# A change to a kernel

A Trainium2 kernel in raw Bass for eight cores. Each change is traced through the code before it is run; then its result is given, and at the end why.

## The inputs

From the reference program:

~~~python
D_MODEL = 1024
BATCH = 1
SEQ = 1024
DEPTH = 1
CHUNK = 64
MIX_WIDTH = D_MODEL
HG_HEADS = 4
HG_DK = 128
HG_DV = 128
HG_WIDTH = HG_HEADS * HG_DV
SW_HEADS = 8
SW_KV_HEADS = 2
SW_GROUP = SW_HEADS // SW_KV_HEADS
SW_HEAD_DIM = 64
SW_WIDTH = SW_HEADS * SW_HEAD_DIM
SW_WINDOW = 128
SW_WIN_CHUNKS = SW_WINDOW // CHUNK
IN_SIZES = (HG_HEADS * HG_DK, HG_HEADS * HG_DK, HG_WIDTH, HG_WIDTH,
            SW_WIDTH, SW_KV_HEADS * SW_HEAD_DIM, SW_KV_HEADS * SW_HEAD_DIM)
IN_OFFS = tuple(int(v) for v in np.cumsum((0,) + IN_SIZES))
IN_COLS = IN_OFFS[-1]
PEER_HEADS = 8
PEER_NKEYS = 128
PEER_NEXP = PEER_NKEYS * PEER_NKEYS
PEER_DKEY = 256
PEER_HALF = PEER_DKEY // 2
PEER_TOPK = 16
PEER_BLOCK = 128
RMS_EPS = 1e-6
kernel_name = "hymba_hgrn2_swa_peer_block"
_drawn_inputs = setup_inputs
def setup_inputs(seed: int = 0) -> dict:
    key = jax.random.key(seed)
    ks = jax.random.split(key, 13)
    f32 = jnp.float32
    nrm = lambda k, shp, sc: jax.random.normal(k, shp, f32) * sc
    return {
        "x": nrm(ks[0], (BATCH, SEQ, D_MODEL), 1.0),
        "norm1_g": 1.0 + nrm(ks[1], (DEPTH, D_MODEL), 0.02),
        "w_in": nrm(ks[2], (DEPTH, D_MODEL, IN_COLS), D_MODEL ** -0.5),
        "hg_lb_logits": nrm(ks[3], (DEPTH + 1, HG_HEADS * HG_DK), 1.0),
        "hg_norm_g": 1.0 + nrm(ks[4], (DEPTH, HG_WIDTH), 0.02),
        "sw_sinks": nrm(ks[5], (DEPTH, SW_HEADS), 0.5),
        "w_out": nrm(ks[6], (DEPTH, MIX_WIDTH, D_MODEL), MIX_WIDTH ** -0.5),
        "norm2_g": 1.0 + nrm(ks[7], (DEPTH, D_MODEL), 0.02),
        "peer_wq": nrm(ks[8], (DEPTH, D_MODEL, PEER_HEADS * PEER_DKEY), D_MODEL ** -0.5),
        "peer_subkeys": nrm(ks[9], (DEPTH, PEER_HEADS, 2, PEER_NKEYS, PEER_HALF), PEER_HALF ** -0.5),
        "peer_u": nrm(ks[10], (DEPTH, PEER_NEXP, D_MODEL), D_MODEL ** -0.5),
        "peer_v": nrm(ks[11], (DEPTH, PEER_NEXP, D_MODEL), PEER_HEADS ** -0.5),
        "final_norm_g": 1.0 + nrm(ks[12], (D_MODEL,), 0.02),
    }
def setup_inputs(seed=0):
    import zlib
    import numpy as np
    out = dict(_drawn_inputs(seed))
    spreads = {}
    factors = {'hg_norm_g': 9.397, 'sw_sinks': 24.164, 'final_norm_g': 24.101, 'norm2_g': 11.208}
    for name, (base, spread) in spreads.items():
        noise = np.random.default_rng([zlib.crc32(name.encode()), seed]).standard_normal(out[name].shape)
        drawn = base * np.exp(spread * noise) if base else spread * noise
        out[name] = __import__('jax').numpy.asarray(drawn.astype(out[name].dtype))
    for name, factor in factors.items():
        out[name] = (out[name] * factor).astype(out[name].dtype)
    return out
~~~

## The kernel

This version passes the check below. Parts that the changes do not touch are left out, as marked.

~~~python
from contextlib import ExitStack
import numpy as np
import concourse.bass as bass
from concourse import mybir
P = 128
F32 = mybir.dt.float32
F32R = mybir.dt.float32r
U32 = mybir.dt.uint32
ALU = mybir.AluOpType
ACT = mybir.ActivationFunctionType
AX_X = mybir.AxisListType.X
NCORES = 8
D = 1024
SEQ = 1024
DC = D // P
PRE = NCORES - 1
HG = 4
HW = HG * P
SW_HEADS, SW_KV, HD, CHUNK = 8, 2, 64, 64
GROUP = SW_HEADS // SW_KV
KV = 2 * SW_KV * HD
WIN = 2 * CHUNK
LEVELS = 7
PH, NKEYS, TOPK = 8, 128, 16
NHK = PH * TOPK
EPS = 1e-6
LOG_FLOOR = 1e-18
ARG_CAP = 80.0
LN_SCALE = 2.0 ** -52
NEG = -3.0e38
PARTS = {"q": (0, HW), "z": (HW, HW), "i": (2 * HW, HW), "gate": (3 * HW, HW),
         "swq": (4 * HW, SW_HEADS * HD), "swkv": (4 * HW + SW_HEADS * HD, KV)}
NORMED = [PRE, 0, 1, PRE - 1] + list(range(2, PRE - 1))
OWN = 0
BATCHES = [slice(0, 1), slice(1, 3), slice(3, 5), slice(5, 1 + PRE)]
def norm_column(j):
    return NORMED.index(j)
def batch_of(column):
    return next(n for n, cols in enumerate(BATCHES) if column < cols.stop)
def shape_constants():
# ... lines 41 to 61 left out
    iota = np.tile(np.arange(TOPK, dtype=np.float32), (P, 1))
# ... lines 63 to 65 left out
    def __init__(self, eng, sem):
        self.eng, self.sem, self.n = eng, sem, 0
    def mark(self, ins):
        self.n += 1
        ins.then_inc(self.sem, 1)
        return self.n
    def until(self, n):
        self.eng.wait_ge(self.sem, n)
    def step(self, ins):
        self.until(self.mark(ins))
def row(ap, width):
    return ap.rearrange("(o n) -> o n", o=1).broadcast_to([P, width])
def inverse_root(nc, s, r, x, tmp):
    s.step(nc.vector.tensor_tensor(tmp, r, r, ALU.mult))
    s.step(nc.vector.tensor_tensor(tmp, tmp, x, ALU.mult))
    s.step(nc.vector.tensor_scalar(tmp, tmp, -0.5, 1.5, ALU.mult, ALU.add))
    s.step(nc.vector.tensor_tensor(r, r, tmp, ALU.mult))
def mixer(nc, a, ident, xown, mixT, wa, wa_lo, wb, wb_lo, quarters, wout, ps, hand):
    with ExitStack() as right, ExitStack() as ctx:
        def sb(name, shape, dt=F32):
            return ctx.enter_context(nc.sbuf_tensor("m_" + name, shape, dt))
        def far(name, shape, dt=F32R):
            return right.enter_context(nc.sbuf_tensor("m_" + name, shape, dt, side="right"))
        def sem(name):
            return ctx.enter_context(nc.semaphore("m_" + name))
        wa_hi = far("wa_hi", [P, 2, DC, HW])
        wb_hi = far("wb_hi", [P, DC, HW])
# ... lines 93 to 101 left out
        stat = sb("stat", [P, 4, 1 + PRE])
# ... lines 103 to 111 left out
        qT, kT = sb("qT", [P, HG, P]), sb("kT", [P, HG, P])
# ... lines 113 to 127 left out
        HALF_OF = {"swq": 0, "q": 1, "swkv": 0, "gate": 1}
        taken = [0]
        def scratch(*shape):
            n = int(np.prod(shape))
            v = wb[:, taken[0]:taken[0] + n]
            taken[0] += n
            assert taken[0] <= DC * HW
            return v.rearrange("p (a b) -> p a b", a=shape[0])
# ... lines 136 to 138 left out
        kvmix = scratch(2, SW_KV * HD)
        def bank(n, k=1, heads=None):
            v = ps[:, n:n + k, :].rearrange("p a b -> p (a b)")
            return v if heads is None else v.rearrange("p (h t) -> p h t", h=heads)
        B_Z, B_I, B_PART, B_BTOT, B_SUF, B_KDV = 0, 1, 2, 3, 4, 5
        B_ZOWN = 3
        B_VOWN, B_CUM, B_KT, B_QT, B_SWQT, B_SWKT = 5, 2, 3, 2, 2, 6
        B_SW = (6, 7)
        B_SQ, B_PT, B_OT, B_LEVELS, B_O, B_ONT, B_OUT = 6, 6, 2, 6, 2, 3, 6
        names = "g1_in xg_in prev_in xown_in tables_in lb_in z0_in z1_in i0_in i1_in swq_in q_in swkv_in gate_in alibi_in level_in xst_in xraw_in"
        L = {n: sem(n) for n in names.split()}
# ... lines 150 to 153 left out
        S = {n: sem(n) for n in names}
# ... lines 155 to 157 left out
        def _(sp):
            def columns_input(j):
                if j > 0:
                    sp.wait_ge(S["xlo"], j)
                sp.dma_start(xraw[:], a["xT"][j]).then_inc(L["xraw_in"], 16)
            def squares_input(k):
                if k > 1:
                    sp.wait_ge(S["ss"], k)
                sp.dma_start(xst[:], a["x"][NORMED[k]]).then_inc(L["xst_in"], 16)
            def half_in(k, part, half):
                cs = slice(half * DC // 2, (half + 1) * DC // 2)
                sp.dma_start(wa[:, k, cs], a["w_" + part][:, cs]).then_inc(L[f"{part}{half}_in"], 16)
            sp.dma_start(xg[:], a["xT"][PRE]).then_inc(L["xg_in"], 16)
            sp.dma_start(g1c[:], a["g1"]).then_inc(L["g1_in"], 16)
            half_in(0, "z", 0)
            columns_input(0)
            for k in range(2):
                sp.dma_start(lb2[:, k, :], row(a["hg_lb_logits"][k], HW)).then_inc(L["lb_in"], 16)
            half_in(0, "z", 1)
            half_in(1, "i", 0)
            sp.dma_start(xown[:], a["x"][PRE]).then_inc(L["xown_in"], 16)
            half_in(1, "i", 1)
            squares_input(1)
            sp.dma_start(ident[:], a["c_ident"]).then_inc(L["tables_in"], 16)
            sp.dma_start(upto[:], a["c_upto"]).then_inc(L["tables_in"], 16)
            sp.dma_start(later[:], a["c_later"]).then_inc(L["tables_in"], 16)
            sp.dma_start(sink[:], row(a["sw_sinks"], SW_HEADS)).then_inc(L["tables_in"], 16)
            sp.dma_start(hgn[:], row(a["hg_norm_g"], HW)).then_inc(L["tables_in"], 16)
            columns_input(1)
            squares_input(2)
            sp.dma_start(stream[0], a["w_swq"]).then_inc(L["swq_in"], 16)
            sp.dma_start(xprev, a["xT_prev"]).then_inc(L["prev_in"], 16)
            columns_input(2)
            sp.dma_start(stream[1], a["w_q"]).then_inc(L["q_in"], 16)
            sp.dma_start(alibi, a["alibi"]).then_inc(L["alibi_in"], 16)
            squares_input(3)
            squares_input(4)
            columns_input(3)
            squares_input(5)
            sp.wait_ge(S["swq_ps"], 1)
            sp.dma_start(stream[0][:, :, 0:KV], a["w_swkv"]).then_inc(L["swkv_in"], 16)
            squares_input(6)
            squares_input(7)
            sp.wait_ge(S["kv_sb"], 1)
            sp.dma_start(level, a["c_level"]).then_inc(L["level_in"], 16)
            columns_input(4)
            sp.wait_ge(S["q_ps"], 1)
            sp.dma_start(stream[1], a["w_gate"]).then_inc(L["gate_in"], 16)
            columns_input(5)
            columns_input(6)
            sp.wait_ge(S["gate_ps"], 1)
            sp.wait_ge(S["oT_ps"], 1)
            sp.dma_start(wout[:], a["w_out"]).then_inc(hand["wout_in"], 16)
            for n in range(4):
                if n == 1:
                    sp.wait_ge(S["pi"], PRE)
                sp.dma_start(quarters[n], a["w_query"][n]).then_inc(hand["wq_in"][n], 16)
        @block.gpsimd
        def _(pool):
            def scale_x(j):
                pool.wait_ge(L["xraw_in"], j * 16 + 16)
                nc.gpsimd.tensor_tensor(xraw[:], xraw[:], g1c[:].unsqueeze(2).broadcast_to([P, DC, P]), ALU.mult).then_inc(S["xs"], 1)
            def rest_of_x(j):
                pool.wait_ge(S["xhi"], j + 1)
                nc.gpsimd.tensor_tensor(xlo[:, j % 2], xraw[:], xhi[:, j % 2].bitcast(F32), ALU.subtract).then_inc(S["xlo"], 1)
            def rest_of_stream(part, rounded):
                for half in range(2):
                    cs = slice(half * DC // 2, (half + 1) * DC // 2)
                    pool.wait_ge(S["wb_hi"], rounded + half + 1)
                    nc.gpsimd.tensor_tensor(stream_lo[1][:, cs], stream[1][:, cs], wb_hi[:, cs].bitcast(F32),
                                            ALU.subtract).then_inc(S[part + "_lo"], 1)
            pool.wait_ge(L["g1_in"], 16)
            for j in range(3):
                scale_x(j)
                rest_of_x(j)
            scale_x(3)
            rest_of_stream("q", 2)
            rest_of_x(3)
            scale_x(4)
            rest_of_x(4)
            rest_of_stream("gate", 4)
            for j in (5, 6):
                scale_x(j)
                rest_of_x(j)
        @block.vector
        def _(dve):
# ... lines 244 to 246 left out
            def inverse_norms(n):
                cols = BATCHES[n]
                dve.wait_ge(S["ss"], cols.stop)
                s.step(v.tensor_scalar(stat[:, 1, cols], stat[:, 0, cols], 1.0 / D, EPS, ALU.mult, ALU.add))
                dve.sem_inc(S["ms"], 1)
                dve.wait_ge(S["rs"], n + 1)
                inverse_root(nc, s, stat[:, 2, cols], stat[:, 1, cols], stat[:, 3, cols])
                dve.sem_inc(S["ready"], 1)
            def rest_of_w(k, half):
                cs = slice(half * DC // 2, (half + 1) * DC // 2)
                dve.wait_ge(S["wa_hi"], 2 * k + half + 1)
                v.tensor_tensor(wa_lo[:, k, cs], wa[:, k, cs], wa_hi[:, k, cs].bitcast(F32), ALU.subtract).then_inc(S["wa_lo"], 1)
            def rest_of_swq():
                for half in range(2):
                    cs = slice(half * DC // 2, (half + 1) * DC // 2)
                    dve.wait_ge(S["wb_hi"], half + 1)
                    v.tensor_tensor(stream_lo[0][:, cs], stream[0][:, cs], wb_hi[:, cs].bitcast(F32), ALU.subtract).then_inc(S["swq_lo"], 1)
            def cap(n):
                dve.wait_ge(S["z_ps"] if n == 0 else S["pz"], max(n, 1))
                col = OWN if n == 0 else norm_column(n - 1)
                v.tensor_scalar(ez[:], bank(B_ZOWN if n == 0 else B_Z), stat[:, 2, col:col + 1], ARG_CAP, ALU.mult, ALU.min).then_inc(S["cap"], 1)
            def keys_and_forget(n):
                dve.wait_ge(S["ex"], n + 1)
                if n == 1:
                    dve.wait_ge(S["kT_ps"], 1)
                    dve.wait_ge(S["b_ps"], 1)
                s.step(v.scalar_tensor_tensor(ff[:], ez[:], 1.0, rz[:], ALU.add, ALU.mult))
                s.step(v.scalar_tensor_tensor(kk[:], ff[:], 2.0, rz[:], ALU.subtract, ALU.mult))
                s.step(v.tensor_tensor(kk[:], kk[:], neg_omlb, ALU.mult))
                s.step(v.tensor_tensor(ff[:], ez[:], kk[:], ALU.mult))
                v.tensor_tensor(ff[:], ff[:], lb, ALU.add).then_inc(S["f"], 1)
            def cap_silu(n):
                dve.wait_ge(S["q_sb" if n == 0 else "gate_sb"], 1)
                e_silu = e_silus[n]
                v.tensor_scalar(e_silu, qg[:, n], -ARG_CAP, -1.0, ALU.max, ALU.mult).then_inc(S["e_silu"], 1)
            def silu(n):
                dve.wait_ge(S["x_silu"], n + 1)
                e_silu = e_silus[n]
                s.step(v.scalar_tensor_tensor(e_silu, e_silu, 1.0, r_silu, ALU.add, ALU.mult))
                s.step(v.scalar_tensor_tensor(e_silu, e_silu, 2.0, r_silu, ALU.subtract, ALU.mult))
                s.step(v.scalar_tensor_tensor(qg[:, n], e_silu, -1.0, qg[:, n], ALU.mult, ALU.mult))
            def decayed_keys(j):
                dve.wait_ge(S["esuf"], j + 1)
                v.tensor_tensor(kd[:], kd[:], kk[:], ALU.mult).then_inc(S["kd"], 1)
            def update_state(j):
                dve.wait_ge(S["kdv_ps"], j + 1)
                for h in range(HG):
                    done = v.scalar_tensor_tensor(state[:, h, :], state[:, h, :], btot[:, h:h + 1],
                                                  bank(B_KDV, 1, HG)[:, h, :], ALU.mult, ALU.add)
                s.step(done)
                dve.sem_inc(S["state"], 1)
            def window_scores():
                dve.wait_ge(L["alibi_in"], 16)
                dve.wait_ge(S["sc_ps"], 1)
                for g in range(SW_KV):
                    hs = slice(g * GROUP, (g + 1) * GROUP)
                    s.step(v.scalar_tensor_tensor(st[:, hs], bank(B_SW[g], 1, GROUP), HD ** -0.5, alibi[:, hs, :], ALU.mult, ALU.add))
                s.step(v.reduce_max(ssum[:, 0, :], st, AX_X))
                s.step(v.tensor_tensor(ssum[:, 0, :], ssum[:, 0, :], sink[:], ALU.max))
                v.tensor_tensor(esink[:], sink[:], ssum[:, 0, :], ALU.subtract)
                v.tensor_tensor(st, st, ssum[:, 0, :].unsqueeze(2).broadcast_to([P, SW_HEADS, WIN]), ALU.subtract).then_inc(S["s"], 1)
            def window_probs():
                dve.wait_ge(S["p"], 1)
                s.step(v.reduce_sum(ssum[:, 0, :], st, AX_X))
                s.step(v.tensor_tensor(ssum[:, 0, :], ssum[:, 0, :], esink[:], ALU.add))
                s.step(v.reciprocal(ssum[:, 1, :], ssum[:, 0, :]))
                v.tensor_tensor(st, st, ssum[:, 1, :].unsqueeze(2).broadcast_to([P, SW_HEADS, WIN]), ALU.mult).then_inc(S["pn"], 1)
# ... lines 314 to 327 left out
            def decayed(h):
                dve.wait_ge(S["E"], h + 1)
                if h == 0:
                    dve.wait_ge(S["qT"], 1)
                    v.tensor_tensor(qb, qT[:], eb[:], ALU.mult)
                s.step(v.tensor_tensor(ke, dec, kT[:, h, :].unsqueeze(1).broadcast_to([P, LEVELS, P]), ALU.mult))
                v.tensor_tensor(dec, dec, qT[:, h, :].unsqueeze(1).broadcast_to([P, LEVELS, P]), ALU.mult).then_inc(S["QK"], 1)
            def weights(h):
                dve.wait_ge(S["hs"], h + 1)
                if h == 0:
                    dve.wait_ge(L["level_in"], 16)
                s.step(v.tensor_tensor(pick, bank(B_LEVELS, 2, LEVELS + 1), level, ALU.mult))
                s.step(v.reduce_sum(attn[:, h, :], pick.rearrange("p l t -> p t l"), AX_X))
                dve.sem_inc(S["at"], 1)
            def outputs():
                dve.wait_ge(S["osq"], HG)
                s.step(v.tensor_scalar(ostat[:, 0, :], ostat[:, 0, :], 1.0 / P, EPS, ALU.mult, ALU.add))
                dve.sem_inc(S["oms"], 1)
                s.step(v.tensor_tensor(oS, bank(B_O, 1, HG), qg[:, 1].rearrange("p (h t) -> p h t", h=HG), ALU.mult))
                dve.wait_ge(S["ors"], 1)
                inverse_root(nc, s, ostat[:, 1, :], ostat[:, 0, :], ostat[:, 2, :])
                v.tensor_tensor(oS, oS, ostat[:, 1, :].unsqueeze(2).broadcast_to([P, HG, P]), ALU.mult).then_inc(S["on"], 1)
# ... lines 350 to 434 left out
        def _(act):
            s = Steps(act, act_steps)
            f = nc.scalar.activation
            def squares(k):
                act.wait_ge(L["xown_in"] if k == 0 else L["xst_in"], max(k, 1) * 16)
                f(bank(B_SQ, 2) if k == 0 else xst[:], xown[:] if k == 0 else xst[:], ACT.Square,
                  accum_out=stat[:, 0, k:k + 1]).then_inc(S["ss"], 1)
            def root(n):
                cols = BATCHES[n]
                act.wait_ge(S["ms"], n + 1)
                s.step(f(stat[:, 2, cols], stat[:, 1, cols], ACT.Ln))
                f(stat[:, 2, cols], stat[:, 2, cols], ACT.Exp, scale=-0.5).then_inc(S["rs"], 1)
            def round_w(k, half):
                cs = slice(half * DC // 2, (half + 1) * DC // 2)
                act.wait_ge(L[f"{'zi'[k]}{half}_in"], 16)
                nc.scalar.copy(wa_hi[:, k, cs], wa[:, k, cs]).then_inc(S["wa_hi"], 1)
            def round_stream(part):
                act.wait_ge(L[part + "_in"], 16)
                if part != "swq":
                    act.wait_ge(S["swq_ps" if part == "q" else "q_ps"], 1)
                for half in range(2):
                    cs = slice(half * DC // 2, (half + 1) * DC // 2)
                    nc.scalar.copy(wb_hi[:, cs], stream[HALF_OF[part]][:, cs]).then_inc(S["wb_hi"], 1)
            def round_x(j):
                act.wait_ge(S["xs"], j + 1)
                if j >= 2:
                    act.wait_ge(S["pi"], j - 1)
                nc.scalar.copy(xhi[:, j % 2], xraw[:]).then_inc(S["xhi"], 1)
            def exps(n):
                act.wait_ge(S["cap"], n + 1)
                s.step(f(ez[:], ez[:], ACT.Exp))
                s.step(f(rz[:], ez[:], ACT.Ln, bias=unit[:], scale=LN_SCALE))
                f(rz[:], rz[:], ACT.Exp, bias=undo[:], scale=-1.0).then_inc(S["ex"], 1)
            def exps_silu(n):
                act.wait_ge(S["e_silu"], n + 1)
                e_silu = e_silus[n]
                s.step(f(e_silu, e_silu, ACT.Exp))
                s.step(f(r_silu, e_silu, ACT.Ln, bias=unit[:], scale=LN_SCALE))
                f(r_silu, r_silu, ACT.Exp, bias=undo[:], scale=-1.0).then_inc(S["x_silu"], 1)
            def log_forget(n):
                act.wait_ge(S["f"], n + 1)
                f(ff[:], ff[:], ACT.Ln, bias=tiny[:]).then_inc(S["logf"], 1)
            def scaled(to, src, made, done):
                act.wait_ge(S["ready"], 1)
                act.wait_ge(S[made], 1)
                f(to, src, ACT.Copy, scale=stat[:, 2, OWN:OWN + 1]).then_inc(S[done], 1)
            def own_kv():
                act.wait_ge(S["prev_ps"], 1)
                own = bank(B_PART)[:, 0:KV]
                before = ps[CHUNK:, B_PART, KV:2 * KV]
                f(swkv[:].rearrange("p n d -> p (n d)"), own, ACT.Copy, scale=stat[:, 2, OWN:OWN + 1])
                f(kvmix[:CHUNK].rearrange("p n d -> p (n d)"), own[:CHUNK], ACT.Copy, scale=stat[:CHUNK, 2, OWN:OWN + 1])
                col = norm_column(PRE - 1)
                act.wait_ge(S["ready"], batch_of(col) + 1)
                f(kvmix[CHUNK:].rearrange("p n d -> p (n d)"), before, ACT.Copy, scale=stat[CHUNK:, 2, col:col + 1]).then_inc(S["kv_sb"], 1)
            def decay_suffix(j):
                act.wait_ge(S["suf_ps"], j + 1)
                if j > 0:
                    act.wait_ge(S["kdv_ps"], j)
                    act.wait_ge(S["state"], j)
                f(kd[:], bank(B_SUF), ACT.Exp)
                f(btot[:], bank(B_BTOT)[:, 0:HG], ACT.Exp).then_inc(S["esuf"], 1)
            def values(j):
                act.wait_ge(S["pi"], j + 1)
                if j > 0:
                    act.wait_ge(S["kdv_ps"], j)
                col = norm_column(j)
                act.wait_ge(S["ready"], batch_of(col) + 1)
                f(vp[:], bank(B_I), ACT.Copy, scale=stat[:, 2, col:col + 1]).then_inc(S["vp"], 1)
            def decays(h):
                act.wait_ge(S["Dl"], h + 1)
                f(dec, dec, ACT.Exp).then_inc(S["E"], 1)
# ... lines 507 to 597 left out
            for h in range(HG):
                f(kd[:, h * P:(h + 1) * P], bank(B_O, 1, HG)[:, h, :], ACT.Square, accum_out=ostat[:, 0, h:h + 1]).then_inc(S["osq"], 1)
            act.wait_ge(S["oms"], 1)
            s.step(f(ostat[:, 1, :], ostat[:, 0, :], ACT.Ln))
            f(ostat[:, 1, :], ostat[:, 1, :], ACT.Exp, scale=-0.5).then_inc(S["ors"], 1)
            act.wait_ge(S["onT_ps"], 1)
            nc.scalar.copy(mixT[:, 0:HG, :], bank(B_ONT, 1, HG)).then_inc(hand["mixed"], 1)
        @block.tensor
        def _(pe):
            mm, tr = nc.tensor.matmul, nc.tensor.transpose
            def three_products(out, x2, w2, halves=None):
                (xh, xl), (wh, wl) = x2, w2
                for c in range(DC):
                    if halves and c % (DC // 2) == 0:
                        pe.wait_ge(halves[0], halves[1] + c // (DC // 2) + 1)
                    for m, (xv, wv) in enumerate(((xh, wh), (xh, wl), (xl, wh))):
                        done = mm(out, xv[:, c, :], wv[:, c, :], start=(c == 0 and m == 0), stop=(c == DC - 1 and m == 2))
                return done
            def project(k, out, done_sem):
                three_products(out, (xo_hi, xo_lo), (wa_hi[:, k], wa_lo[:, k]), (S["wa_lo"], 2 * k)).then_inc(S[done_sem], 1)
            def project_stream(part):
                three_products(bank(B_PART), (xo_hi, xo_lo), (wb_hi, stream_lo[HALF_OF[part]]),
                               (S[part + "_lo"], 0)).then_inc(S[part + "_ps"], 1)
            def forgets_before(j):
                pe.wait_ge(S["xlo"], j + 1)
                if j > 0:
                    pe.wait_ge(S["cap"], j + 1)
                three_products(bank(B_Z), (xhi[:, j % 2], xlo[:, j % 2]), (wa_hi[:, 0], wa_lo[:, 0])).then_inc(S["pz"], 1)
            def values_before(j):
                if j > 0:
                    pe.wait_ge(S["vp"], j)
                three_products(bank(B_I), (xhi[:, j % 2], xlo[:, j % 2]), (wa_hi[:, 1], wa_lo[:, 1])).then_inc(S["pi"], 1)
            def suffix_sums(j):
                pe.wait_ge(S["logf"], j + 2)
                if j == 0:
                    pe.wait_ge(S["kT"], 1)
                else:
                    pe.wait_ge(S["esuf"], j)
                mm(bank(B_SUF), later[:], ff[:], start=True, stop=True)
                for h in range(HG):
                    done = mm(bank(B_BTOT)[:, h:h + 1], ff[:, h * P:(h + 1) * P], ones[:], start=True, stop=True)
                done.then_inc(S["suf_ps"], 1)
# ... lines 640 to 649 left out
            def turned(to, src, done_sem):
                for h in range(HG):
                    done = tr(bank(to, 1, HG)[:, h, :], src[:, h * P:(h + 1) * P], ident[:])
                done.then_inc(S[done_sem], 1)
            def level_scores(h):
                pe.wait_ge(S["QK"], h + 1)
                if h == 0:
                    pe.wait_ge(S["s"], 1)
                else:
                    pe.wait_ge(S["pT"], 1)
                    pe.wait_ge(S["at"], h)
                sc = bank(B_LEVELS, 2, LEVELS + 1)
                for n in range(LEVELS):
                    mm(sc[:, n, :], ke[:, n, :], dec[:, n, :], start=True, stop=True)
                mm(sc[:, LEVELS, :], kT[:, h, :], qT[:, h, :], start=True, stop=True).then_inc(S["hs"], 1)
            def window_keys():
                pe.wait_ge(L["swkv_in"], 16)
                pe.wait_ge(S["swq_sb"], 1)
                for c in range(DC):
                    mm(bank(B_PART)[:, 0:KV], xg[:, c, :], stream[0][:, c, 0:KV], start=(c == 0), stop=(c == DC - 1))
                pe.wait_ge(S["xpg"], 1)
                for c in range(DC):
                    done = mm(ps[CHUNK:, B_PART, KV:2 * KV], xprev[:, c, :], stream[0][:, c, 0:KV], start=(c == 0), stop=(c == DC - 1))
                done.then_inc(S["prev_ps"], 1)
            def window_turned():
                pe.wait_ge(S["kv_sb"], 1)
                pe.wait_ge(S["ss"], 1)
                for i in range(GROUP):
                    tr(bank(B_SWQT, 1, GROUP)[:, i, :], swq[:, i].rearrange("p g d -> p (g d)"), ident[:])
                tr(bank(B_SWKT)[:, P:2 * P], swkv[:, 0], ident[:])
                tr(bank(B_SWKT)[:, 2 * P:3 * P], kvmix[:, 0], ident[:]).then_inc(S["swT_ps"], 1)
# ... lines 681 to 690 left out
            def window_probs_turned():
                pe.wait_ge(S["pn"], 1)
                pe.wait_ge(S["at"], 1)
                for h in range(SW_HEADS):
                    done = tr(bank(B_PT, 2, SW_HEADS)[:, h, :], st[:, h], ident[:])
                done.then_inc(S["pT_ps"], 1)
# ... lines 697 to 706 left out
            def window_half_out(first, end):
                for half, c in [(half, c) for half in range(2) for c in range(HG, DC)][first:end]:
                    mm(bank(B_OUT + half), mixT[:, c, :], wout[:, c, half * HW:(half + 1) * HW], start=(c == HG), stop=False)
# ... lines 710 to 748 left out
            suffix_sums(4)
            pe.wait_ge(S["qT"], 1)
            project_stream("gate")
            level_scores(2)
# ... lines 753 to 760 left out
            suffix_sums(6)
            pe.wait_ge(S["at"], HG)
            pe.wait_ge(S["oT"], 1)
            for h in range(HG):
# ... lines 765 to 772 left out
            done.then_inc(S["O_ps"], 1)
            window_half_out(3, 7)
            pe.wait_ge(S["on"], 1)
            turned(B_ONT, oS.rearrange("p h t -> p (h t)"), "onT_ps")
            window_half_out(7, D // HW * (DC - HG))
def experts(nc, a, ident, xown, mixT, quarters, rings, LATE, wout, ps, hand):
    with ExitStack() as ctx:
        def sb(name, shape, dt=F32):
            return ctx.enter_context(nc.sbuf_tensor("e_" + name, shape, dt))
        def sem(name):
            return ctx.enter_context(nc.semaphore("e_" + name))
        RING, DIAGS, SET = 12, 8, 4
        ON_PE = NHK - 2
        u, vr = [r[:, 0:D] for r in rings], [r[:, D:2 * D] for r in rings]
        skT = sb("skT", [P, 2 * PH, NKEYS])
        grow = sb("grow", [P, D])
        iota = sb("iota", [P, TOPK])
        h2 = sb("h2", [P, D])
        hT = sb("hT", [P, DC, P])
        qT = sb("qT", [P, 2, 2, P])
        ss = sb("ss", [P, PH, 2, NKEYS])
        junk = sb("junk", [P, 2, D])
        diag = sb("diag", [P, DIAGS, P])
        v12, i12f, c12f = (sb(n, [P, 2, TOPK]) for n in ("v12", "i12f", "c12f"))
        i12, c12 = (sb(n, [P, 2, TOPK], U32) for n in ("i12", "c12"))
        cand = sb("cand", [P, TOPK, TOPK])
# ... lines 799 to 802 left out
        rowf, rows = sb("rowf", [P, TOPK]), sb("rows", [P, PH, TOPK], U32)
        gates = sb("gates", [P, PH, TOPK])
        zsum = sb("zsum", [P, 2])
        dots, acts, wts = (sb(n, [P, NHK]) for n in ("dots", "acts", "wts"))
        g2c = sb("g2c", [P, DC])
        sumsq, stat = sb("sumsq", [P, 2, 2]), sb("stat", [P, 5, 2])
        def bank(n, k=1, parts=None):
            v = ps[:, n:n + k, :].rearrange("p a b -> p (a b)")
            return v if parts is None else v.rearrange("p (h t) -> p h t", h=parts)
        B_H, B_Q, B_S, B_Y = 0, 2, 4, 6
        sk_in, g2c_in, g2_in, gf_in, iota_in, out_sem = (sem(n) for n in ("sk_in", "g2c_in", "g2_in", "gf_in", "iota_in", "out_sem"))
        HALVES = [slice(half * HW, (half + 1) * HW) for half in range(2)]
        uv_in = [sem(f"uv_in{n}") for n in range(RING)]
        names = "out_ps x1 ss ms rs h2 xT_ps hT q_ps qT s_ps ss_sb sx gx rows gates dot diag wts vd y fin".split()
        S = {n: sem(n) for n in names}
        act_steps, dve_steps = sem("act_steps"), sem("dve_steps")
        block = ctx.enter_context(nc.Block())
        @block.sync
        def _(sp):
            sp.dma_start(g2c[:], a["g2"]).then_inc(g2c_in, 16)
            sp.dma_start(grow[:], row(a["norm2_g"], D)).then_inc(g2_in, 16)
            sp.dma_start(skT[:], a["subkeysT"]).then_inc(sk_in, 16)
            sp.dma_start(iota[:], a["c_iota"]).then_inc(iota_in, 16)
            sp.wait_ge(S["h2"], 1)
            sp.dma_start(grow[:], row(a["final_norm_g"], D)).then_inc(gf_in, 16)
            for half in range(2):
                sp.wait_ge(S["fin"], half + 1)
                sp.dma_start(a["out"][:, HALVES[half]], h2[:, HALVES[half]]).then_inc(out_sem, 16)
            sp.wait_ge(out_sem, 32)
        @block.gpsimd
        def _(pool):
            def gather(s):
                if s >= RING:
                    pool.wait_ge(S["vd"], s - RING + 1)
                elif s == LATE:
                    pool.wait_ge(S["q_ps"], 2)
                at = rows[:, s // TOPK, s % TOPK:s % TOPK + 1]
                pool.indirect_dma_start(rings[s % RING], None, a["peer_uv"],
                                        bass.IndirectOffsetOnAxis(ap=at, axis=0)).then_inc(uv_in[s % RING], 16)
            for s in range(NHK):
                if s == 0:
                    pool.wait_ge(S["rows"], 1)
                elif s == TOPK // 2:
                    pool.wait_ge(S["rows"], 2)
                elif s % TOPK == 0:
                    pool.wait_ge(S["rows"], s // TOPK + 2)
                gather(s)
        @block.vector
        def _(dve):
            s = Steps(dve, dve_steps)
            v = nc.vector
            def add_to_x(done_sem, half):
                dve.wait_ge(done_sem, half + 1)
                v.tensor_tensor(xown[:, HALVES[half]], xown[:, HALVES[half]], bank(B_Y + half), ALU.add).then_inc(S["x1"], 1)
            def inverse_norm(n):
                total, mean, root, tmp = (stat[:, k, n:n + 1] for k in range(1, 5))
                dve.wait_ge(S["ss"], 2 * n + 2)
                s.step(v.tensor_tensor(total, sumsq[:, n, 0:1], sumsq[:, n, 1:2], ALU.add))
                s.step(v.tensor_scalar(mean, total, 1.0 / D, EPS, ALU.mult, ALU.add))
                dve.sem_inc(S["ms"], 1)
                dve.wait_ge(S["rs"], n + 1)
                inverse_root(nc, s, root, mean, tmp)
                return root
            def first8(pair):
                return [s.mark(v.max(vals[:, 0:8], src)) for src, vals, _ in pair][-1]
            def drop8(pair, width):
                for n, (src, vals, idx) in enumerate(pair):
                    v.max_index(idx[:, 0:8], vals[:, 0:8], src)
                    done = s.mark(v.match_replace(rest[:, n, 0:width], vals[:, 0:8], src, NEG))
                s.until(done)
            def next8(pair, width):
                s.until([s.mark(v.max(vals[:, 8:16], rest[:, n, 0:width])) for n, (_, vals, _) in enumerate(pair)][-1])
            def find8(pair, width):
                s.until([s.mark(v.max_index(idx[:, 8:16], vals[:, 8:16], rest[:, n, 0:width]))
                         for n, (_, vals, idx) in enumerate(pair)][-1])
            def against_best(h):
                s.step(v.tensor_tensor(gates[:, h, :], best[:], best[:, 0:1].broadcast_to([P, TOPK]), ALU.subtract))
                dve.sem_inc(S["sx"], 1)
            def locate(h, lo, hi, n):
# ... lines 882 to 895 left out
                else:
                    s.step(v.scalar_tensor_tensor(rowf[:, ks], e12[:, 0, ks], float(NKEYS), e12[:, 1, ks], ALU.mult, ALU.add))
                    v.tensor_copy(rows[:, h, ks], rowf[:, ks]).then_inc(S["rows"], 1)
            def choose_first():
                for n in range(6):
                    choose(0, n)
                sums = cand[:].rearrange("p m n -> p (m n)")
                s.step(v.max_index(besti[:, 0:8], best[:, 0:8], sums))
                for n in range(6):
                    locate(0, 0, 8, n)
                s.step(v.match_replace(rest[:, 0, :], best[:, 0:8], sums, NEG))
                for n in (7, 8):
                    choose(0, n)
                for n in range(6):
                    locate(0, 8, TOPK, n)
                against_best(0)
                choose(0, 15)
            def choose(h, n):
                keys = [(ss[:, h, c, :], v12[:, c, :], i12[:, c, :]) for c in range(2)]
                sums = [(cand[:].rearrange("p m n -> p (m n)"), best[:], besti[:])]
                if n == 0:
                    dve.wait_ge(S["ss_sb"], h + 1)
                    s.until(first8(keys))
                elif n == 1:
                    drop8(keys, NKEYS)
                elif n == 2:
                    next8(keys, NKEYS)
                elif n == 3:
                    find8(keys, NKEYS)
                elif n == 4:
                    v.tensor_copy(i12f[:], i12[:])
                    s.step(v.tensor_tensor(cand[:], v12[:, 0, :].unsqueeze(2).broadcast_to([P, TOPK, TOPK]),
                                           v12[:, 1, :].unsqueeze(1).broadcast_to([P, TOPK, TOPK]), ALU.add))
                elif n == 5:
                    s.until(first8(sums))
                elif n == 6:
                    drop8(sums, TOPK * TOPK)
                elif n == 7:
                    next8(sums, TOPK * TOPK)
                elif n == 8:
                    find8(sums, TOPK * TOPK)
                elif n == 9:
                    against_best(h)
                    locate(h, 0, TOPK, 0)
                elif n < 15:
                    locate(h, 0, TOPK, n - 9)
                else:
                    dve.wait_ge(S["gx"], h + 1)
                    s.step(v.reduce_sum(zsum[:, 0:1], gates[:, h, :], AX_X))
                    s.step(v.reciprocal(zsum[:, 1:2], zsum[:, 0:1]))
                    v.tensor_scalar(gates[:, h, :], gates[:, h, :], zsum[:, 1:2], None, ALU.mult).then_inc(S["gates"], 1)
            for half in range(2):
                add_to_x(S["out_ps"], half)
            dve.wait_ge(g2c_in, 16)
            for half in range(2):
                cs = slice(half * DC // 2, (half + 1) * DC // 2)
                dve.wait_ge(S["xT_ps"], half + 1)
                v.tensor_tensor(hT[:, cs, :], bank(B_H + half, 1, DC // 2), g2c[:, cs].unsqueeze(2).broadcast_to([P, DC // 2, P]),
                                ALU.mult).then_inc(S["hT"], 1)
            root = inverse_norm(0)
            dve.wait_ge(g2_in, 16)
            v.scalar_tensor_tensor(h2[:], xown[:], root, grow[:], ALU.mult, ALU.mult).then_inc(S["h2"], 1)
            dve.wait_ge(iota_in, 16)
            choose_first()
            for slot in range(NHK):
                h, k = divmod(slot, TOPK)
                dve.wait_ge(uv_in[slot % RING], 16 * (slot // RING) + 16)
                if slot >= 2:
                    dve.wait_ge(S["dot"], slot - 1)
                v.scalar_tensor_tensor(junk[:, slot % 2], u[slot % RING], 1.0, h2[:], ALU.mult, ALU.mult,
                                       accum_out=dots[:, slot:slot + 1]).then_inc(S["dot"], 1)
                if h + 1 < PH and k <= 5:
                    for n in range(3 * k, min(3 * k + 3, 16)):
                        choose(h + 1, n)
            dve.wait_ge(S["wts"], 1)
            for slot in range(ON_PE, NHK):
                s.step(v.scalar_tensor_tensor(xown[:], vr[slot % RING], wts[:, slot:slot + 1], xown[:], ALU.mult, ALU.add))
            for half in range(2):
                add_to_x(S["y"], half)
            root = inverse_norm(1)
            dve.wait_ge(gf_in, 16)
            for cs in HALVES:
                v.scalar_tensor_tensor(h2[:, cs], xown[:, cs], root, grow[:, cs], ALU.mult, ALU.mult).then_inc(S["fin"], 1)
        @block.scalar
        def _(act):
            s = Steps(act, act_steps)
            f = nc.scalar.activation
            def squares(n):
                if n > 0:
                    act.wait_ge(S["dot"], NHK)
                for half, cs in enumerate(HALVES):
                    act.wait_ge(S["x1"], 2 * n + half + 1)
                    f(junk[:, 0, cs], xown[:, cs], ACT.Square, accum_out=sumsq[:, n, half:half + 1]).then_inc(S["ss"], 1)
                act.wait_ge(S["ms"], n + 1)
                s.step(f(stat[:, 3, n:n + 1], stat[:, 2, n:n + 1], ACT.Ln))
                f(stat[:, 3, n:n + 1], stat[:, 3, n:n + 1], ACT.Exp, scale=-0.5).then_inc(S["rs"], 1)
            def queries(h):
                act.wait_ge(S["q_ps"], h + 1)
                if h >= 2:
                    act.wait_ge(S["s_ps"], h - 1)
                nc.scalar.copy(qT[:, h % 2], bank(B_Q + h % 2)[:, 0:2 * P].rearrange("p (n t) -> p n t", n=2)).then_inc(S["qT"], 1)
            def scores(h):
                act.wait_ge(S["h2"], 1)
                act.wait_ge(S["s_ps"], h + 1)
                f(ss[:, h], bank(B_S + h % 2)[:, 0:2 * P].rearrange("p (n t) -> p n t", n=2), ACT.Copy,
                  scale=stat[:, 3, 0:1]).then_inc(S["ss_sb"], 1)
            def exps(h):
                act.wait_ge(S["sx"], h + 1)
                f(gates[:, h, :], gates[:, h, :], ACT.Exp).then_inc(S["gx"], 1)
            squares(0)
            for h in range(2):
                queries(h)
                scores(h)
            exps(0)
            for n in range(NHK // SET):
                h, part = divmod(n, TOPK // SET)
                if part == 0 and h + 2 < PH:
                    queries(h + 2)
                if part == 1 and h + 2 < PH:
                    scores(h + 2)
                if part == 1 and h + 1 < PH:
                    exps(h + 1)
                at = slice(n * SET, (n + 1) * SET)
                act.wait_ge(S["dot"], (n + 1) * SET)
                s.step(f(acts[:, at], dots[:, at], ACT.Gelu))
                if part == 0:
                    act.wait_ge(S["gates"], h + 1)
                for slot in range(n * SET, (n + 1) * SET):
                    k = slot % TOPK
                    done = s.mark(f(wts[:, slot:slot + 1], gates[:, h, k:k + 1], ACT.Copy, scale=acts[:, slot:slot + 1]))
                s.until(done)
                if (n + 1) * SET > ON_PE:
                    act.sem_inc(S["wts"], 1)
                for slot in range(n * SET, min((n + 1) * SET, ON_PE)):
                    if slot >= DIAGS:
                        act.wait_ge(S["vd"], slot - DIAGS + 1)
                    f(diag[:, slot % DIAGS], ident[:], ACT.Copy, scale=wts[:, slot:slot + 1]).then_inc(S["diag"], 1)
            nc.scalar.preload_act_table_set("natural_log_exp_and_others")
            squares(1)
        @block.tensor
        def _(pe):
            mm, tr = nc.tensor.matmul, nc.tensor.transpose
            def queries(h):
                if h % 2 == 0:
                    pe.wait_ge(hand["wq_in"][h // 2], 16)
                if h >= 2:
                    pe.wait_ge(S["qT"], h - 1)
                w = quarters[h // 2]
                for n in range(2):
                    at = (h % 2 * 2 + n) * P
                    for c in range(DC):
                        if h == 0 and n == 0 and c % (DC // 2) == 0:
                            pe.wait_ge(S["hT"], c // (DC // 2) + 1)
                        done = mm(bank(B_Q + h % 2)[:, n * P:(n + 1) * P], w[:, c, at:at + P], hT[:, c, :], start=(c == 0), stop=(c == DC - 1))
                done.then_inc(S["q_ps"], 1)
            def scores(h):
                pe.wait_ge(S["qT"], h + 1)
                if h >= 2:
                    pe.wait_ge(S["ss_sb"], h - 1)
                for n in range(2):
                    done = mm(bank(B_S + h % 2)[:, n * P:(n + 1) * P], qT[:, h % 2, n, :], skT[:, 2 * h + n, :], start=True, stop=True)
                done.then_inc(S["s_ps"], 1)
            pe.wait_ge(hand["mixed"], 1)
            for half in range(2):
                for c in range(HG):
                    done = mm(bank(B_Y + half), mixT[:, c, :], wout[:, c, HALVES[half]], start=False, stop=(c == HG - 1))
                done.then_inc(S["out_ps"], 1)
            for c in range(DC):
                if c % (DC // 2) == 0:
                    pe.wait_ge(S["x1"], c // (DC // 2) + 1)
                done = tr(bank(B_H, 2, DC)[:, c, :], xown[:, c * P:(c + 1) * P], ident[:])
                if (c + 1) % (DC // 2) == 0:
                    done.then_inc(S["xT_ps"], 1)
            queries(0)
            pe.wait_ge(sk_in, 16)
            scores(0)
            queries(1)
            scores(1)
            for n in range(NHK // SET):
                h, part = divmod(n, TOPK // SET)
                if part == 0 and h + 2 < PH:
                    queries(h + 2)
                if part == 1 and h + 2 < PH:
                    scores(h + 2)
                for slot in range(n * SET, min((n + 1) * SET, ON_PE)):
                    pe.wait_ge(S["diag"], slot + 1)
                    for half in range(2):
                        done = mm(bank(B_Y + half), diag[:, slot % DIAGS], vr[slot % RING][:, HALVES[half]],
                                  start=(slot == 0), stop=(slot == ON_PE - 1))
                        if slot == ON_PE - 1:
                            done.then_inc(S["y"], 1)
                    if slot < ON_PE - 1:
                        done.then_inc(S["vd"], 1)
def build(nc, a):
    with ExitStack() as ctx:
        def sb(name, shape, dt=F32):
            return ctx.enter_context(nc.sbuf_tensor(name, shape, dt))
        def sem(name):
            return ctx.enter_context(nc.semaphore(name))
        ident = sb("ident", [P, P])
        xown = sb("xown", [P, D])
        mixT = sb("mixT", [P, DC, P])
        with nc.sbuf_tensor("wa", [P, 2, DC, HW], F32) as wa, nc.sbuf_tensor("wb", [P, 2 * DC * HW], F32) as wb:
            pass
        wa_lo, wb_lo = sb("wa_lo", [P, 2, DC, HW], F32R), sb("wb_lo", [P, 2 * DC * HW], F32R)
        ps = ctx.enter_context(nc.psum_tensor("ps", [P, 8, 512], F32))
        hand = {"mixed": sem("mixed"), "wout_in": sem("wout_in"), "wq_in": [sem(f"wq_in{n}") for n in range(4)]}
        def far(name, shape):
            return nc.sbuf_tensor(name, shape, F32, side="right")
# ... lines 1105 to 1116 left out
    def arr(n):
        return np.ascontiguousarray(inputs[n])
    def parts_first(w):
        return np.ascontiguousarray(w.reshape(DC, P, -1).transpose(1, 0, 2))
    shared, first, alibi = shape_constants()
    w_in, wq = arr("w_in")[0], arr("peer_wq")[0]
    for n, (at, width) in PARTS.items():
# ... lines 1124 to 1135 left out
    before = np.concatenate([np.zeros((PRE, P, D), x.dtype), x], 0)
# ... lines 1137 to 1143 left out
def kernel(**inputs):
# ... lines 1145 to 1148 left out
    a = {name: nc.dram_tensor(name, v.shape, mybir.dt.from_np(v.dtype), kind="ExternalInput").ap()
         for name, v in maps[0].items()}
    a["out"] = nc.dram_tensor("out", (P, D), F32, kind="ExternalOutput").ap()
# ... lines 1152 to 1155 left out
~~~

## The check

Each version is built for the chip and then run in the instruction-level simulator with its race detector on. The run must end, and the outputs must be finite and agree with the reference within bounds. A version can fail by a data race, a semaphore race, a deadlock, NaN or inf, wrong values, a read of memory that it has not written, or a refusal by the build. The simulator fills memory that was never written with NaN and refuses most reads of bytes that still belong to an earlier tile.

## Change 1, to the kernel above

~~~diff
--- before.py
+++ after.py
@@ -76,8 +76,11 @@
 def row(ap, width):
     return ap.rearrange("(o n) -> o n", o=1).broadcast_to([P, width])
 def inverse_root(nc, s, r, x, tmp):
-    s.step(nc.vector.tensor_tensor(tmp, r, r, ALU.mult))
-    s.step(nc.vector.tensor_tensor(tmp, tmp, x, ALU.mult))
+    if r.shape[1] == 1:
+        s.step(nc.vector.scalar_tensor_tensor(tmp, r, r, x, ALU.mult, ALU.mult))
+    else:
+        s.step(nc.vector.tensor_tensor(tmp, r, r, ALU.mult))
+        s.step(nc.vector.tensor_tensor(tmp, tmp, x, ALU.mult))
     s.step(nc.vector.tensor_scalar(tmp, tmp, -0.5, 1.5, ALU.mult, ALU.add))
     s.step(nc.vector.tensor_tensor(r, r, tmp, ALU.mult))
 def mixer(nc, a, ident, xown, mixT, wa, wa_lo, wb, wb_lo, quarters, wout, ps, hand):
@@ -782,7 +785,10 @@
         def sem(name):
             return ctx.enter_context(nc.semaphore("e_" + name))
         RING, DIAGS, SET = 12, 8, 4
+        TAPER = (2, 2, 1, 1, 1, 1)
         ON_PE = NHK - 2
+        sizes = [SET] * ((NHK - sum(TAPER)) // SET) + list(TAPER)
+        GROUPS = [slice(sum(sizes[:n]), sum(sizes[:n + 1])) for n in range(len(sizes))]
         u, vr = [r[:, 0:D] for r in rings], [r[:, D:2 * D] for r in rings]
         skT = sb("skT", [P, 2 * PH, NKEYS])
         grow = sb("grow", [P, D])
@@ -813,7 +819,7 @@
         sk_in, g2c_in, g2_in, gf_in, iota_in, out_sem = (sem(n) for n in ("sk_in", "g2c_in", "g2_in", "gf_in", "iota_in", "out_sem"))
         HALVES = [slice(half * HW, (half + 1) * HW) for half in range(2)]
         uv_in = [sem(f"uv_in{n}") for n in range(RING)]
-        names = "out_ps x1 ss ms rs h2 xT_ps hT q_ps qT s_ps ss_sb sx gx rows gates dot diag wts vd y fin".split()
+        names = "out_ps x1 ss ms rs h2 xT_ps hT q_ps qT s_ps ss_sb sx gx rows gates dot diag wts vd y xf xgf root fin0 fin1".split()
         S = {n: sem(n) for n in names}
         act_steps, dve_steps = sem("act_steps"), sem("dve_steps")
         block = ctx.enter_context(nc.Block())
@@ -826,7 +832,7 @@
             sp.wait_ge(S["h2"], 1)
             sp.dma_start(grow[:], row(a["final_norm_g"], D)).then_inc(gf_in, 16)
             for half in range(2):
-                sp.wait_ge(S["fin"], half + 1)
+                sp.wait_ge(S[f"fin{half}"], 1)
                 sp.dma_start(a["out"][:, HALVES[half]], h2[:, HALVES[half]]).then_inc(out_sem, 16)
             sp.wait_ge(out_sem, 32)
         @block.gpsimd
@@ -847,6 +853,10 @@
                 elif s % TOPK == 0:
                     pool.wait_ge(S["rows"], s // TOPK + 2)
                 gather(s)
+            pool.wait_ge(gf_in, 16)
+            for half, cs in enumerate(HALVES):
+                pool.wait_ge(S["xf"], half + 1)
+                nc.gpsimd.tensor_tensor(h2[:, cs], xown[:, cs], grow[:, cs], ALU.mult).then_inc(S["xgf"], 1)
         @block.vector
         def _(dve):
             s = Steps(dve, dve_steps)
@@ -856,7 +866,7 @@
                 v.tensor_tensor(xown[:, HALVES[half]], xown[:, HALVES[half]], bank(B_Y + half), ALU.add).then_inc(S["x1"], 1)
             def inverse_norm(n):
                 total, mean, root, tmp = (stat[:, k, n:n + 1] for k in range(1, 5))
-                dve.wait_ge(S["ss"], 2 * n + 2)
+                dve.wait_ge(S["ss"], 2 + n)
                 s.step(v.tensor_tensor(total, sumsq[:, n, 0:1], sumsq[:, n, 1:2], ALU.add))
                 s.step(v.tensor_scalar(mean, total, 1.0 / D, EPS, ALU.mult, ALU.add))
                 dve.sem_inc(S["ms"], 1)
@@ -959,6 +969,9 @@
             choose_first()
             for slot in range(NHK):
                 h, k = divmod(slot, TOPK)
+                if slot == NHK - 1:
+                    for half in range(2):
+                        add_to_x(S["y"], half)
                 dve.wait_ge(uv_in[slot % RING], 16 * (slot // RING) + 16)
                 if slot >= 2:
                     dve.wait_ge(S["dot"], slot - 1)
@@ -968,27 +981,38 @@
                     for n in range(3 * k, min(3 * k + 3, 16)):
                         choose(h + 1, n)
             dve.wait_ge(S["wts"], 1)
-            for slot in range(ON_PE, NHK):
-                s.step(v.scalar_tensor_tensor(xown[:], vr[slot % RING], wts[:, slot:slot + 1], xown[:], ALU.mult, ALU.add))
-            for half in range(2):
-                add_to_x(S["y"], half)
+            s.step(v.scalar_tensor_tensor(xown[:], vr[ON_PE % RING], wts[:, ON_PE:ON_PE + 1], xown[:], ALU.mult, ALU.add))
+            dve.wait_ge(S["wts"], 2)
+            for cs in HALVES:
+                v.scalar_tensor_tensor(xown[:, cs], vr[(NHK - 1) % RING][:, cs], wts[:, NHK - 1:NHK], xown[:, cs],
+                                       ALU.mult, ALU.add).then_inc(S["xf"], 1)
+            dve.wait_ge(S["xf"], 2)
+            s.step(v.scalar_tensor_tensor(junk[:, 0, HALVES[1]], xown[:, HALVES[1]], 1.0, xown[:, HALVES[1]], ALU.mult, ALU.mult,
+                                          accum_out=sumsq[:, 1, 1:2]))
             root = inverse_norm(1)
-            dve.wait_ge(gf_in, 16)
-            for cs in HALVES:
-                v.scalar_tensor_tensor(h2[:, cs], xown[:, cs], root, grow[:, cs], ALU.mult, ALU.mult).then_inc(S["fin"], 1)
+            dve.sem_inc(S["root"], 1)
+            dve.wait_ge(S["xgf"], 2)
+            v.tensor_scalar(h2[:, HALVES[1]], h2[:, HALVES[1]], root, None, ALU.mult).then_inc(S["fin1"], 1)
         @block.scalar
         def _(act):
             s = Steps(act, act_steps)
             f = nc.scalar.activation
-            def squares(n):
-                if n > 0:
-                    act.wait_ge(S["dot"], NHK)
-                for half, cs in enumerate(HALVES):
-                    act.wait_ge(S["x1"], 2 * n + half + 1)
-                    f(junk[:, 0, cs], xown[:, cs], ACT.Square, accum_out=sumsq[:, n, half:half + 1]).then_inc(S["ss"], 1)
+            def rough_root(n):
                 act.wait_ge(S["ms"], n + 1)
                 s.step(f(stat[:, 3, n:n + 1], stat[:, 2, n:n + 1], ACT.Ln))
                 f(stat[:, 3, n:n + 1], stat[:, 3, n:n + 1], ACT.Exp, scale=-0.5).then_inc(S["rs"], 1)
+            def first_squares():
+                for half, cs in enumerate(HALVES):
+                    act.wait_ge(S["x1"], half + 1)
+                    f(junk[:, 0, cs], xown[:, cs], ACT.Square, accum_out=sumsq[:, 0, half:half + 1]).then_inc(S["ss"], 1)
+                rough_root(0)
+            def last_squares():
+                act.wait_ge(S["xf"], 1)
+                f(junk[:, 1, HALVES[0]], xown[:, HALVES[0]], ACT.Square, accum_out=sumsq[:, 1, 0:1]).then_inc(S["ss"], 1)
+                rough_root(1)
+                act.wait_ge(S["root"], 1)
+                act.wait_ge(S["xgf"], 1)
+                f(h2[:, HALVES[0]], h2[:, HALVES[0]], ACT.Copy, scale=stat[:, 3, 1:2]).then_inc(S["fin0"], 1)
             def queries(h):
                 act.wait_ge(S["q_ps"], h + 1)
                 if h >= 2:
@@ -1002,36 +1026,35 @@
             def exps(h):
                 act.wait_ge(S["sx"], h + 1)
                 f(gates[:, h, :], gates[:, h, :], ACT.Exp).then_inc(S["gx"], 1)
-            squares(0)
+            first_squares()
             for h in range(2):
                 queries(h)
                 scores(h)
             exps(0)
-            for n in range(NHK // SET):
-                h, part = divmod(n, TOPK // SET)
-                if part == 0 and h + 2 < PH:
+            for at in GROUPS:
+                h, k = divmod(at.start, TOPK)
+                if k == 0 and h + 2 < PH:
                     queries(h + 2)
-                if part == 1 and h + 2 < PH:
+                if k == SET and h + 2 < PH:
                     scores(h + 2)
-                if part == 1 and h + 1 < PH:
+                if k == SET and h + 1 < PH:
                     exps(h + 1)
-                at = slice(n * SET, (n + 1) * SET)
-                act.wait_ge(S["dot"], (n + 1) * SET)
+                act.wait_ge(S["dot"], at.stop)
                 s.step(f(acts[:, at], dots[:, at], ACT.Gelu))
-                if part == 0:
+                if k == 0:
                     act.wait_ge(S["gates"], h + 1)
-                for slot in range(n * SET, (n + 1) * SET):
+                for slot in range(at.start, at.stop):
                     k = slot % TOPK
                     done = s.mark(f(wts[:, slot:slot + 1], gates[:, h, k:k + 1], ACT.Copy, scale=acts[:, slot:slot + 1]))
                 s.until(done)
-                if (n + 1) * SET > ON_PE:
+                if at.stop > ON_PE:
                     act.sem_inc(S["wts"], 1)
-                for slot in range(n * SET, min((n + 1) * SET, ON_PE)):
+                for slot in range(at.start, min(at.stop, ON_PE)):
                     if slot >= DIAGS:
                         act.wait_ge(S["vd"], slot - DIAGS + 1)
                     f(diag[:, slot % DIAGS], ident[:], ACT.Copy, scale=wts[:, slot:slot + 1]).then_inc(S["diag"], 1)
             nc.scalar.preload_act_table_set("natural_log_exp_and_others")
-            squares(1)
+            last_squares()
         @block.tensor
         def _(pe):
             mm, tr = nc.tensor.matmul, nc.tensor.transpose
~~~

### Trace

**1.** The diff, hunk by hunk.
- `inverse_root`: when `r.shape[1] == 1`, one `scalar_tensor_tensor(tmp, r, r, x, mult, mult)` replaces two multiplies.
- `experts` constants: `TAPER`, `sizes`, `GROUPS`.
- Semaphores: `fin` goes; `xf xgf root fin0 fin1` come.
- Sync queue: waits `fin0` and `fin1` at 1.
- GpSimd tail: `h2 = xown * grow` per half after `gf_in`, `xf`; increments `xgf`.
- `inverse_norm`: waits `ss >= 2 + n`.
- Vector loop: at slot 127, `add_to_x(S["y"], half)` for both halves before that slot's dot.
- Vector tail: slot 126 into all of `xown`, slot 127 by halves, squares of half 1 into `junk[:, 0]`, the root, scaling of half 1.
- Scalar: `first_squares`, `last_squares`, loop over `GROUPS`, two `wts` increments, scaling of half 0.

**2.** `inverse_root`. Could the new operand be wrong? The scalar is `r`, [P, 1], in SBUF; the value is (r*r)*x, as before. Mixer batch 0 has width 1 and `root` is [P, 1]; batches of width 2 and 3 take the else branch. All inputs are on 128 partitions starting in one quadrant. Each instruction is stepped. Sound.

**3.** `GROUPS`. `sum(TAPER)` is 8, so there are 30 groups of 4 covering 0..119, then 120-121, 122-123, 124, 125, 126, 127. Total 128. First trip: start 0, h=0, k=0. Second: k=4, which equals `SET`. Group 112: h=7, k=0, waits `gates >= 8`. `choose(7, 15)` runs at h=6, k=5 and gives the eighth `gates` increment. Group 120 has k=8 and no extra calls. The inner loop reassigns `k` only after its last test. Counts agree.

**4.** Does the moved `add_to_x(S["y"], ...)` deadlock? `y` comes from PE's slot 125, which waits `diag >= 126`. The scalar queue makes that in group 125, after `dot >= 126`. Vector has issued dots 0..126 by then. `vd >= 118` for diag 125 comes from PE slot 117. PE's loop still reaches slot 125 in its `n = 31` trip, without a wait on later dots. The gather for slot 127 needs `vd >= 116`. No cycle. With the old groups of 4, group 124..127 would have waited on dot 128; the taper removes that.

**5.** Banks 6 and 7: half 0 increments `y` to 1 and half 1 to 2, and the skill page on TensorE says matmuls complete in program order. Vector reads bank 6 after `y >= 1` and bank 7 after `y >= 2`. PE does not write those banks again. `x1` rises to 3 and 4, and only values 1 and 2 are waited for. Closed.

**6.** Who orders the new write of `xown` with its next reader on the same engine? Vector's sequence near the end is:
- dot 126, with `dot` becoming 127 on completion;
- `add_to_x` half 0 and half 1, writing `xown`, incrementing `x1` to 3 and 4;
- `dve.wait_ge(uv_in[127 % 12], ...)`, that is index 7, a DMA semaphore;
- `dve.wait_ge(S["dot"], 126)`, met by dot 125;
- dot 127, incrementing `dot` to 128;
- `dve.wait_ge(S["wts"], 1)`;
- `scalar_tensor_tensor(xown[:], vr[126 % 12], wts[:, 126:127], xown[:], ...)`, reading and writing all of `xown`.

Question: does `wts >= 1` imply that `add_to_x` has finished? The first increment comes from the group with `at.stop > 126`, which is slice(126, 127). That group waits `act.wait_ge(S["dot"], 127)`. Value 127 is reached by dots 0..126, all issued before `add_to_x`. Dot 127 would be value 128, awaited only by the next group and thus by `wts >= 2`.

**7.** Could another wait carry it? `x1 >= 3` or `x1 >= 4` is awaited nowhere. `dve_steps` has no mark between `add_to_x` and the slot 126 update: `choose` does not run with h=7. `y` precedes `add_to_x`. The DMA wait comes from a gather that depends on `vd`, not on `xown`. Nothing covers it.

**8.** Does Vector's queue order alone suffice? The Trainium skill's VectorE page says the DRAIN does not make a same-engine read-after-write safe, although one intervening op removed the measured stale read on silicon. Dot 127 does intervene here. The check, however, concerns recorded ordering. The loop itself guards `junk[:, slot % 2]` against the write two slots earlier with `dve.wait_ge(S["dot"], slot - 1)`, also with an op between, which indicates that a nearby op is not being counted as an order. In the old tail the `xown` updates were each stepped, then `add_to_x` ran, and the later read of `xown` sat behind `ss`, itself behind `x1`. The move dropped that chain. Both the read and the overwrite of `xown` are unordered with the `add_to_x` writes.

**9.** The rest of the tail. Slot 126's update is stepped. Slot 127's halves follow `wts >= 2`, hence `dot >= 128`; then `xf >= 2` is awaited. Writing `junk[:, 0, HALVES[1]]` after dot 126, and the scalar write of `junk[:, 1, HALVES[0]]` after dot 127, are both behind dot 128. `sumsq[:, 1, 0]` and `[:, 1, 1]` are separate words. `ss` reaches 2 + 1 = 3, matching `2 + n`.

**10.** GpSimd overwrites `h2` after `xf >= 1`, behind dot 128, the last dot that reads `h2`. `grow` is complete at `gf_in >= 16`. Operands are all SBUF. Scalar scales half 0 after `root` and `xgf >= 1`; Vector scales half 1 after `xgf >= 2`, with `root` stepped in `inverse_root`. `fin0` and `fin1` each have one producer, so the output DMAs are ordered. Arithmetic is x*g*root, unchanged in value apart from rounding.

**11.** Weighing. No deadlock, legality or value fault was found. The single fault is the read and overwrite of `xown` by the slot 126 update, with no wait after `add_to_x`. It is missing on every schedule, since `wts >= 1` only reaches back to dot 126. The forecast is a data race report on `xown` between two Vector instructions. The remaining doubt is whether the detector counts the intervening dot 127 as ordering.

Verdict before the run: it fails with a data race (chance of passing: 9 in 100).

### Result

The version failed with a data race.

~~~text
RaceCondition: Single-core race (core 0)
READ(xown) without proper synchronization with prior op WRITE(xown) which is DVE instruction #599, but this READ is only synchronized with DVE instructions through #598.
Prior Instruction I-2949 : DVE TensorTensor wait:S[e_y]>=1 out=[dt.float32@xown_set:[[1024, 128], [1, 512]]] in=[dt.float32@xown_set:[[1024, 128], [1, 512]], dt.float32@ps_set+3072:[[4096, 128], [1, 512]]] op=AluOpType.add  update:S[e_x1]++1
Current Instruction I-2956 : DVE TensorScalarPtr wait:S[e_wts]>=1 out=[dt.float32@xown_set:[[1024, 128], [1, 1024]]] in=[dt.float32@wout_set+1024:[[8192, 128], [1, 1024]], dt.float32@e_wts_set+126:[[128, 128], [1, 1]], dt.float32@xown_set:[[1024, 128], [1, 1024]]] op0=AluOpType.mult reverse0=False op1=AluOpType.add reverse1=False apply_transpose=False is_tensor_scalar_addr=False is_scalar_tensor_tensor=True is_tensor_tensor_scan=False negate_second_output=False  update:S[e_dve_steps]++1
~~~

## Trying a fix

Step 6 found this. DVE #599, I-2949, is `add_to_x` half 0; I-2956 is the slot 126 update, whose `wts >= 1` reaches only #598, dot 126. The repair must await both halves: `x1 >= 4` before that update.

~~~diff
--- before.py
+++ after.py
@@ -982,4 +982,5 @@
                         choose(h + 1, n)
             dve.wait_ge(S["wts"], 1)
+            dve.wait_ge(S["x1"], 4)
             s.step(v.scalar_tensor_tensor(xown[:], vr[ON_PE % RING], wts[:, ON_PE:ON_PE + 1], xown[:], ALU.mult, ALU.add))
             dve.wait_ge(S["wts"], 2)
~~~

The four `x1` increments are the two early additions and the two moved ones, all issued before the new wait, so it cannot deadlock and it orders both halves of `xown`. Each later update is stepped or behind `xf`. The remaining risk is a second fault in the new tail, around `h2`, `junk` or `sumsq`; steps 9 and 10 found their waits in place, so a pass is likely. Chance of passing: 90 in 100.

The patched version passed the check.

The pass confirms that the missing wait was the whole reported fault and that no second one showed; the patched version was not run on a chip. The wait cures the fault: the slot 126 update follows the completion of both adds. The move, the taper and the split tail all stay. It gives up only the freedom to start that update before the adds finish.

## Why change 1 failed

The deciding rule comes from the message: position on the Vector queue does not count as ordering, so a completion wait or an explicit drain must cover the writer. Before the change, `squares(1)` waited for both adds through `x1`, and Vector's next read of `xown` stood behind `ss`.

On a chip the evidence points to no harm. The Trainium skill says a same-engine read after write can be stale, but that one intervening Vector op removed the stale read where measured, and dot 127 intervenes. The message objects all the same. This kernel was not run on a chip.

The trace in hindsight. The trace's forecast was right, and by the true cause. Steps 6 and 7 decided it, and both hold. Recounted, 127 % 12 = 7, 127 - 12 + 1 = 116, 125 - 8 + 1 = 118, and the groups are 30 of four plus eight slots, 128 in all.

The result settles the doubt left in steps 8 and 11: the detector does not take the intervening dot 127 as ordering. Step 8 had inferred this from the `junk` guard, which was a guess about the checker until the message. No finding rested on left-out lines. The patched version passed with one added wait, which agrees with the trace's view that this was the single fault.

To carry over. When a write is moved to another place on a Vector queue, take the next access to that buffer and work out which instruction its semaphore value proves complete. If that is an instruction before the moved writer, this check needs an explicit drain between them or a further wait: on the writer's own increment, or on any count that is reached only after the writer has completed.
